# Two attention and mixture-of-experts layers, then two attention, convolution and feed-forward layers

A Trainium2 kernel in raw Bass, and a series of changes to it. Each change is traced through the code, then its result is given.

The kernel gives the tensor, scalar, vector and sync engines one program each and orders them with counting semaphores. The sync engine walks `plan` and streams weights through eight slabs, and each slab is reloaded only after the tensor engine has read its previous content. Matmul results pass through rings of PSUM banks: `ps_a` (two banks) is emptied by the scalar engine, `ps_v` (four) by the vector engine, and `a_full`, `a_free`, `v_full` and `v_free` count fills and releases. In `mixture`, each round gathers tokens into `xg` with the one-hot matrix `sg`, runs eight experts for each of four pairs, and adds the results back into `x` through `sgT`. A drain that carries an increment marks the points where an engine's earlier writes must have landed.

## The inputs

The reference program's inputs, by name, type and shape:

~~~text
x: float32 [1, 256, 1024]
positions: int32 [1, 256]
attn_norm: float32 [2, 1024]
w_in: float32 [2, 1024, 1960]
b_f: float32 [2, 8]
q_norm: float32 [2, 256]
w_uq: float32 [2, 256, 768]
kv_norm: float32 [2, 128]
w_ukv: float32 [2, 128, 1024]
fox_out_norm: float32 [2, 512]
mla_out_norm: float32 [2, 512]
w_o: float32 [2, 1024, 1024]
ffn_norm: float32 [2, 1024]
w_group: float32 [2, 1024, 8]
w_router: float32 [2, 1024, 32]
w_gate: float32 [2, 32, 1024, 256]
w_up: float32 [2, 32, 1024, 256]
w_down: float32 [2, 32, 256, 1024]
final_norm: float32 [1024]
w_in_2: float32 [2, 1024, 7168]
b_gate_2: float32 [2, 3072]
conv_w_2: float32 [2, 31, 1, 512]
conv_b_2: float32 [2, 512]
conv_ln_g_2: float32 [2, 512]
conv_ln_b_2: float32 [2, 512]
w_conv_out_2: float32 [2, 512, 1024]
lam_q1_2: float32 [2, 64]
lam_k1_2: float32 [2, 64]
lam_q2_2: float32 [2, 64]
lam_k2_2: float32 [2, 64]
diff_subln_g_2: float32 [2, 128]
w_diff_out_2: float32 [2, 512, 1024]
w_moba_out_2: float32 [2, 512, 1024]
w_o_2: float32 [2, 1024, 1024]
ln1_g_2: float32 [2, 1024]
ln1_b_2: float32 [2, 1024]
w_ff1_2: float32 [2, 1024, 4096]
b_ff1_2: float32 [2, 4096]
w_ff2_2: float32 [2, 4096, 1024]
b_ff2_2: float32 [2, 1024]
ln2_g_2: float32 [2, 1024]
ln2_b_2: float32 [2, 1024]
~~~

## The kernel

This version passes the check below. Parts that the changes do not touch are left out, as marked.

~~~python
import math
from contextlib import ExitStack
import concourse.bass as bass
from concourse import mybir
F32 = mybir.dt.float32
I32 = mybir.dt.int32
ALU = mybir.AluOpType
ACT = mybir.ActivationFunctionType
AX = mybir.AxisListType
P = 128
SEQ = 256
TT = SEQ // P
D = 1024
KD = D // P
DEPTH = 2
HEADS = 8
HD = 64
WIDTH = HEADS * HD
ROPE = 32
MLA_QK = HD + ROPE
IN_WIDTH = 1960
TAIL = IN_WIDTH - 3 * WIDTH
Q_RANK = 256
KV_RANK = 128
GROUPS = 8
PER_GROUP = 4
EXPERTS = GROUPS * PER_GROUP
D_EXPERT = 256
SLOTS = 64
PAIRS = GROUPS // 2
MAX_ROUNDS = SEQ // SLOTS
TAPS = 31
CONV_CH = 512
IN_COLS = 7168
D_FF = 4096
DIFF_V = 128
EPS1 = 1e-6
EPS2 = 1e-5
ALPHA = (2.0 * DEPTH) ** 0.25
NEG = -1e30
SLAB = 2048
SLABS = 8
BANK = 512
TWO_PI = 2 * math.pi
PI_A = 6.28125
PI_B = 0.0019353071693331003
PI_C = TWO_PI - PI_A - PI_B
PI_MAX = 3.1415925
ROUND = 12582912.0
CONST_PARTS = [("ident", 128), ("turn2", 128), ("turn1", 96), ("cos", 256), ("sin", 256), ("mask", 256),
               ("upto", 512), ("ones", 128), ("mean", 128), ("iota", 64), ("freq", 1), ("rev", 8)]
VEC_PARTS = [("attn_norm", 16), ("ffn_norm", 16), ("q_norm", 4), ("kv_norm", 2), ("fox_out_norm", 8),
             ("mla_out_norm", 8), ("diff_subln_g_2", 2), ("b_ff1_2", 64), ("b_gate_2", 48),
             ("conv_w_2", 2 * TAPS * 4), ("conv_b_2", 8), ("conv_ln_g_2", 8), ("conv_ln_b_2", 8)]
VEC_ROWS = 512
# ... lines 56 to 63 left out
    def __init__(self):
        self.n = 0
    def up(self, k=1):
        self.n += k
        return self.n
def build(nc, io, out):
    co, vo = offsets(CONST_PARTS), offsets(VEC_PARTS)
    ctx = ExitStack()
    with ctx:
        def sb(name, shape, dt=F32):
            return ctx.enter_context(nc.sbuf_tensor(name, shape, dt))[(slice(None),) * len(shape)]
        def sem(name):
            return ctx.enter_context(nc.semaphore(name))
# ... lines 77 to 93 left out
        ps_a = ctx.enter_context(nc.psum_tensor("ps_a", [P, 2, BANK], F32))
        ps_v = ctx.enter_context(nc.psum_tensor("ps_v", [P, 4, BANK], F32))
        ps_o = ctx.enter_context(nc.psum_tensor("ps_o", [P, 2, BANK], F32))
# ... lines 97 to 104 left out
        def const(name, n):
            return cst[:, co[name]:co[name] + n]
        def vec(name, i):
            at = vo[name] + i
            return vecs[:, at:at + 1]
# ... lines 110 to 203 left out
        gates_ready, gates_used, mT_ready = sem("gates_ready"), sem("gates_used"), sem("mT_ready")
        relu_ready, h_ready = sem("relu_ready"), sem("h_ready")
        x_final = sem("x_final")
        vecs_ready = sem("vecs_ready")
        rows_used = sem("rows_used")
        ff_read = sem("ff_read")
        moe = []
        for l in range(DEPTH):
            moe.append({n: sem(f"moe{l}_{n}") for n in (
                "a_full", "a_free", "v_full", "v_free", "sg_ready", "in_act", "in_dve", "h_ready", "down_done",
                "y_free", "ys_act", "ys_dve", "pe_done", "act_done", "dve_done")})
            moe[l]["full"] = [sem(f"moe{l}_full{i}") for i in range(SLABS)]
        A_IN, V_IN, V_OUT = 6, 8, 4
        PER_PAIR = 2 * PER_GROUP
        A_ROUND, V_ROUND = A_IN + PAIRS * PER_PAIR, V_IN + PAIRS * PER_PAIR + V_OUT
        def cols(w, a, n, kt=KD):
            return w[:, a:a + n].rearrange("(k p) n -> p k n", p=P), kt * n
        plan = []
        for l in range(DEPTH):
            w = io["w_in"][l]
            t0 = 3 * WIDTH
            plan += [cols(w, t0, 256), cols(w, t0 + 256, TAIL - 256)]
            plan += [cols(w, a, 256) for a in (WIDTH, WIDTH + 256, 0, 256, 2 * WIDTH, 2 * WIDTH + 256)]
            plan += [(io["w_uq"][l].rearrange("(k p) n -> p k n", p=P), 2 * 768),
                     (io["w_ukv"][l].rearrange("(k p) n -> p k n", p=P), 1024)]
# ... lines 229 to 232 left out
            plan += [cols(w, a, 256) for a in (512, 768, 0, 256)]
            plan += [cols(w, a, 256) for a in range(1024, 4096, 256)]
            plan += [cols(w, a, 256) for a in range(4096, IN_COLS, 256)]
            for n in ("w_diff_out_2", "w_moba_out_2", "w_conv_out_2"):
                plan += [cols(io[n][l], 512 * i, 512, 4) for i in range(2)]
            plan += [cols(io["w_o_2"][l], 256 * n, 256) for n in range(4)]
            plan += [cols(io["w_ff1_2"][l], 256 * n, 256) for n in range(16)]
            plan += [(io["w_ff2_2"][l][256 * n:256 * n + 256, :].rearrange("(k p) n -> p k n", p=P), 2048)
                     for n in range(16)]
        static0 = sum(not isinstance(i, int) for i in plan[:DEPTH * 15])
        LOAD_ROWS = 4 + 12 + 12 + 6 + 4
        slab_read = []
        STEPS = [(s, t, half) for s in range(2) for t in range(TT) for half in range(2)]
        FILL = [2, 1, 2, 1, 2, 1, 2, 1]
        block = ctx.enter_context(nc.Block())
        @block.tensor
        def _(pe):
            mm = nc.tensor.matmul
            na, nv, no, nslab = Tally(), Tally(), Tally(), Tally()
# ... lines 252 to 254 left out
            def bank_a():
                n = na.up()
                pe.wait_ge(a_free, n)
                return ps_a[:, (n - 1) % 2, :]
            def bank_v():
                n = nv.up()
                pe.wait_ge(v_free, n)
                return ps_v[:, (n - 1) % 4, :]
            def bank_o():
                n = no.up()
                pe.wait_ge(o_free, n)
                return ps_o[:, (n - 1) % 2, :]
            def slab(kt, n):
                q = nslab.up() - 1
                pe.wait_ge(slab_full[q % SLABS], 16 * (q // SLABS + 1))
                return slabs[:, q % SLABS, 0:kt * n].rearrange("p (k n) -> p k n", n=n)
            def read(full, n, count=1):
                slab_read.extend([(full, n)] * count)
            def turn(src, nk):
                pe.wait_ge(xs_ready, n_xs.up())
                for b in range(nk // 2):
                    bank = bank_v() if b % 2 else bank_a()
                    for kk in range(2):
                        for t in range(TT):
                            k = 2 * b + kk
                            last = nc.tensor.transpose(bank[:, kk * SEQ + t * P:kk * SEQ + (t + 1) * P],
                                                       src[:, t, k * P:(k + 1) * P], ident)
                    last.then_inc(v_full if b % 2 else a_full, 1)
                pe.wait_ge(xT_act, n_xa.up((nk // 2 + 1) // 2))
                pe.wait_ge(xT_dve, n_xv.up(nk // 4))
# ... lines 285 to 350 left out
            def halves(q, k):
                return lambda h: (q[HD * (h % 2):HD * (h % 2) + HD, h // 2, :],
                                  k[HD * (h % 2):HD * (h % 2) + HD, h // 2, :])
# ... lines 354 to 442 left out
            def mixture(l):
# ... lines 444 to 463 left out
                with pe.Fori(0, rounds) as r:
                    a, v = Tally(), Tally()
                    def take_a():
                        n = a.up()
                        pe.wait_ge(m["a_free"], r * A_ROUND + n)
                        return ps_a[:, (n - 1) % 2, :]
                    def take_v():
                        n = v.up()
                        pe.wait_ge(m["v_free"], r * V_ROUND + n)
                        return ps_v[:, (n - 1) % 4, :]
                    pe.wait_ge(m["sg_ready"], r + 1)
                    for k in range(KD):
                        bank = take_v() if k % 2 else take_a()
                        for u in range(TT):
                            last = mm(bank, xs[:, u, k * P:(k + 1) * P], sg[:, u, :],
                                      start=(u == 0), stop=(u == TT - 1))
                        last.then_inc(m["v_full" if k % 2 else "a_full"], 1)
                    for e in range(PER_GROUP):
                        bank = take_v() if e >= 2 else take_a()
                        for u in range(TT):
                            last = mm(bank, gl[:, u, e:e + 1].broadcast_to([P, P]), sg[:, u, :],
                                      start=(u == 0), stop=(u == TT - 1))
                        last.then_inc(m["v_full" if e >= 2 else "a_full"], 1)
                    for b in range(2):
                        bank = take_v()
                        for i in range(2):
                            for t in range(TT):
                                pair = 2 * b + i
                                last = nc.tensor.transpose(bank[:, i * SEQ + t * P:i * SEQ + (t + 1) * P],
                                                           sg[:, t, pair * P:(pair + 1) * P], ident)
                        last.then_inc(m["v_full"], 1)
                    with pe.Fori(0, PAIRS) as p:
                        c = r * PAIRS + p
                        def expert_slab(n):
                            pe.wait_ge(m["full"][n % SLABS], c * (16 * (3 * PER_PAIR // SLABS)) + 16 * (n // SLABS + 1))
                            return slabs[:, n % SLABS, :]
                        def down(j):
                            if j == 0:
                                pe.wait_ge(m["y_free"], c * 2 + 2)
                            w = expert_slab(3 * j + 2).rearrange("p (k n) -> p k n", k=2)
                            pe.wait_ge(m["h_ready"], c * PER_PAIR + j + 3)
                            g, e = j // PER_GROUP, j % PER_GROUP
                            for n in range(2):
                                for k in range(2):
                                    last = mm(ps_o[g * SLOTS:(g + 1) * SLOTS, n, :], hm[:, j % 2, k, :],
                                              w[:, k, n * BANK:(n + 1) * BANK],
                                              start=(e == 0 and k == 0), stop=(e == PER_GROUP - 1 and k == 1),
                                              skip_group_check=True)
                            last.then_inc(m["down_done"], 1)
                        pe.wait_ge(m["in_act"], (r + 1) * A_IN)
                        pe.wait_ge(m["in_dve"], (r + 1) * V_IN)
                        for j in range(PER_PAIR):
                            g = j // PER_GROUP
                            for what in range(2):
                                w = expert_slab(3 * j + what).rearrange("p (k n) -> p k n", k=KD)
                                if what:
                                    pe.wait_ge(m["v_free"], r * V_ROUND + p * PER_PAIR + V_IN + j + 1)
                                    bank = ps_v[:, j % 4, :]
                                else:
                                    pe.wait_ge(m["a_free"], r * A_ROUND + p * PER_PAIR + A_IN + j + 1)
                                    bank = ps_a[:, j % 2, :]
                                for f in range(2):
                                    for k in range(KD):
                                        last = mm(bank[:, f * SLOTS:(f + 1) * SLOTS], w[:, k, f * P:(f + 1) * P],
                                                  xg[:, k, bass.ds(p * P + g * SLOTS, SLOTS)],
                                                  start=(k == 0), stop=(k == KD - 1))
                                last.then_inc(m["v_full" if what else "a_full"], 1)
                            if j:
                                down(j - 1)
                        down(PER_PAIR - 1)
                    pe.wait_ge(m["ys_act"], (r + 1) * PAIRS)
                    pe.wait_ge(m["ys_dve"], (r + 1) * PAIRS)
                    for t in range(TT):
                        for n in range(2):
                            i = 2 * t + n
                            pe.wait_ge(m["v_free"], r * V_ROUND + V_IN + PAIRS * PER_PAIR + i + 1)
                            for pair in range(PAIRS):
                                last = mm(ps_v[:, i, :], sgT[:, pair, t * P:(t + 1) * P],
                                          ys[:, pair, n * BANK:(n + 1) * BANK],
                                          start=(pair == 0), stop=(pair == PAIRS - 1))
                            last.then_inc(m["v_full"], 1)
                pe.drain().then_inc(m["pe_done"], 1)
                pe.wait_ge(m["act_done"], 1)
                pe.wait_ge(m["dve_done"], 1)
            def mixer2(l):
                turn(x, KD)
                for _ in range(2):
                    features(a_full)
                for _ in range(2):
                    features(v_full)
                for q, k in ((qT, kT), (qB, kB)):
                    for _ in range(4):
                        features(a_full)
                    for _ in range(2):
                        tokens(xT)
                    pe.wait_ge(qk_raw, n_raw.up(4))
                    for y in (q, k):
                        for b in range(2):
                            bank = bank_v()
                            mm(bank, turn2, y[:, 2 * b:2 * b + 2, :], start=True, stop=True).then_inc(v_full, 1)
                pe.wait_ge(qk_ready, n_qk.up())
                pe.wait_ge(v_ready, n_v.up())
                def fill(g):
                    for _ in range(FILL[g]):
                        features(a_full)
                attention([halves(qT, kT), halves(qB, kB)], [(v1, DIFF_V, 2), (vB, HD, 1)], fill)
                pe.wait_ge(conv_sum, l + 1)
                bank = bank_v()
                for i in range(4):
                    last = mm(bank[:, 0:SEQ], mean_w, cv[:, i, :], start=(i == 0), stop=(i == 3))
                last.then_inc(v_full, 1)
                turn(oc, KD)
                for _ in range(4):
                    src = xT[:, 0:4, :] if _ < 2 else xT[:, 4:8, :]
                    features(v_full, 4, src, 512)
                pe.wait_ge(conv_sq, l + 1)
                bank = bank_v()
                for i in range(4):
                    last = mm(bank[:, 0:SEQ], mean_w, cv_sq[:, i, :], start=(i == 0), stop=(i == 3))
                last.then_inc(v_full, 1)
                pe.wait_ge(conv_ready, l + 1)
                for _ in range(2):
                    features(v_full, 4, cv, 512)
                pe.wait_ge(mT_ready, l + 1)
                for _ in range(4):
                    tokens(mT)
                turn(x, KD)
                for _ in range(16):
                    features(a_full)
                banks = [bank_v() for _ in range(4)]
                for i in range(16):
                    w = slab(2, D)
                    pe.wait_ge(h_ready, 16 * l + i + 1)
                    for t in range(TT):
                        for n in range(2):
                            for k in range(2):
                                last = mm(banks[2 * t + n], hT[:, 2 * i + k, t * P:(t + 1) * P],
                                          w[:, k, n * BANK:(n + 1) * BANK], start=(i == 0 and k == 0),
                                          stop=(i == 15 and k == 1))
                    last.then_inc(ff_read, 1)
                    read(ff_read, 16 * l + i + 1)
                pe.drain().then_inc(v_full, 4)
            pe.wait_ge(const_in, 16)
            pe.wait_ge(vec_rows_in, 16)
            bank = bank_v()
            for i in range(VEC_ROWS // P):
                last = nc.tensor.transpose(bank[:, i * P:(i + 1) * P], xs[:, 0, i * P:(i + 1) * P], ident)
            last.then_inc(v_full, 1)
            for l in range(DEPTH):
                mixer1(l)
                mixture(l)
            for l in range(DEPTH):
                mixer2(l)
        @block.scalar
        def _(act):
            f = nc.scalar.activation
            na = Tally()
            n_smax = Tally()
            def bank_a():
                n = na.up()
                act.wait_ge(a_full, n)
                return ps_a[:, (n - 1) % 2, :]
            def two(bank):
                return bank.rearrange("p (a b) -> p a b", b=SEQ)
            def turned(nk, gain):
                for b in range(0, nk // 2, 2):
                    bank = two(bank_a())
                    for kk in range(2):
                        k = 2 * b + kk
                        g = gain(k)
                        if g is None:
                            nc.scalar.copy(xT[:, k, :], bank[:, kk, :])
                        else:
                            f(xT[:, k, :], bank[:, kk, :], ACT.Copy, scale=g)
                        last = None
                    act.drain().then_inc(xT_act, 1)
                    act.sem_inc(a_free, 1)
            def attention(fill):
# ... lines 642 to 648 left out
                def copies(g):
                    _, t, _ = STEPS[g]
                    for blk in range(t + 1):
# ... lines 652 to 654 left out
                        if blk < t:
                            last.then_inc(a_free, 1)
                    last.then_inc(pt_ready, 1)
                    act.drain().then_inc(a_free, 1)
                exps(0)
                for g in range(len(STEPS)):
# ... lines 661 to 663 left out
                    fill(g)
            def mixer1(l):
                turned(KD, lambda k: vec("attn_norm", KD * l + k))
                nc.scalar.copy(k_rope[0:MLA_QK, :], bank_a()[0:MLA_QK, 0:SEQ]).then_inc(a_free, 1)
                for b in range(2):
                    nc.scalar.copy(kT[:, 2 * b:2 * b + 2, :], two(bank_a())).then_inc(a_free, 1)
                for b in range(2):
                    nc.scalar.mul(qT[:, 2 * b:2 * b + 2, :], two(bank_a()), HD ** -0.5).then_inc(a_free, 1)
                act.wait_ge(f_arg_ready, l + 1)
                f(fl, fn, ACT.Exp)
                act.drain()
                f(fl, fl, ACT.Ln, bias=1.0).then_inc(f_log_ready, 1)
                bank = two(bank_a())
                for k in range(2):
                    last = f(cT[:, k, :], bank[:, k, :], ACT.Copy, scale=vec("q_norm", 2 * l + k))
                last.then_inc(xT_act, 1)
                act.drain().then_inc(a_free, 1)
                act.wait_ge(rope_ready, 2)
                for pair in range(HEADS // 2):
                    nc.scalar.mul(qM[0:MLA_QK, 2 * pair:2 * pair + 2, :], two(bank_a())[0:MLA_QK],
                                  MLA_QK ** -0.5).then_inc(qk_raw, 1)
                    act.drain().then_inc(a_free, 1)
                for pair in range(HEADS // 2):
                    nc.scalar.copy(kM[0:HD, 2 * pair:2 * pair + 2, :], two(bank_a())[0:HD]).then_inc(a_free, 1)
                act.drain().then_inc(qk_raw, 2)
                attention(lambda g: None)
                turned(KD, lambda k: vec("fox_out_norm", 4 * l + k) if k < 4 else vec("mla_out_norm", 4 * l + k - 4))
            def mixture(l):
                m = moe[l]
                turned(KD, lambda k: vec("ffn_norm", KD * l + k))
                act.wait_ge(route_arg, l + 1)
                f(ex, ex, ACT.Exp).then_inc(route_exp, 1)
                act.drain().then_inc(m["a_free"], 2)
                act.wait_ge(rounds_ready, l + 1)
                rounds = act.value_load(rounds_i[0:1, 0:1], min_val=1, max_val=MAX_ROUNDS)
                with act.Fori(0, rounds) as r:
                    for i in range(A_IN):
                        act.wait_ge(m["a_full"], r * A_ROUND + i + 1)
                        if i < 4:
                            f(xg[:, 2 * i, :], ps_a[:, i % 2, :], ACT.Copy,
                              scale=vec("ffn_norm", KD * l + 2 * i)).then_inc(m["in_act"], 1)
                        else:
                            nc.scalar.copy(gb[:, i - 4, :], ps_a[:, i % 2, :]).then_inc(m["in_act"], 1)
                        act.drain().then_inc(m["a_free"], 1)
                    with act.Fori(0, PAIRS) as p:
                        c = r * PAIRS + p
                        for j in range(PER_PAIR):
                            act.wait_ge(m["a_full"], r * A_ROUND + p * PER_PAIR + A_IN + j + 1)
                            act.wait_ge(m["h_ready"], c * PER_PAIR + j + 1)
                            f(silu_g[:, j % 2, :, :],
                              ps_a[:, j % 2, 0:2 * SLOTS].rearrange("p (f s) -> p f s", f=2),
                              ACT.Silu).then_inc(m["a_free"], 1)
                        act.wait_ge(m["down_done"], (c + 1) * PER_PAIR)
                        nc.scalar.copy(ys[:, bass.ds(p, 1), 0:BANK], ps_o[:, 0:1, :]).then_inc(m["ys_act"], 1)
                        act.drain().then_inc(m["y_free"], 1)
                act.drain().then_inc(m["act_done"], 1)
            def mixer2(l):
                turned(KD, lambda k: None)
                for b in range(2):
                    f(sig[:, 2 * b:2 * b + 2, :], two(bank_a()), ACT.Sigmoid).then_inc(a_free, 1)
                act.drain().then_inc(sig_ready, 1)
                for q, k in ((qT, kT), (qB, kB)):
                    for b in range(2):
                        nc.scalar.mul(q[:, 2 * b:2 * b + 2, :], two(bank_a()), HD ** -0.5).then_inc(a_free, 1)
                    for b in range(2):
                        nc.scalar.copy(k[:, 2 * b:2 * b + 2, :], two(bank_a())).then_inc(a_free, 1)
                    act.drain().then_inc(qk_raw, 4)
                act.wait_ge(lam_arg, l + 1)
                f(lam[:, 0:2], lam[:, 0:2], ACT.Exp).then_inc(lam_exp, 1)
                done = Tally()
                def fill(g):
                    for _ in range(FILL[g]):
                        bank = two(bank_a())
                        for i in range(2):
                            n = 2 * done.n + i
                            last = f(gates[:, n, :], bank[:, i, :], ACT.Sigmoid, bias=vec("b_gate_2", 24 * l + n))
                        last.then_inc(a_free, 1)
                        done.up()
                attention(fill)
                act.drain().then_inc(gates_ready, 1)
                turned(KD, lambda k: vec("diff_subln_g_2", l) if k < 4 else None)
                act.wait_ge(conv_norm, l + 1)
                for i in range(4):
                    last = f(cv[:, i, :], cd[:, i, :], ACT.Silu, bias=vec("conv_ln_b_2", 4 * l + i),
                             scale=vec("conv_ln_g_2", 4 * l + i))
                last.then_inc(conv_ready, 1)
                turned(KD, lambda k: None)
                for s in range(16):
                    bank = two(bank_a())
                    for i in range(2):
                        n = 2 * s + i
                        last = f(hT[:, n, :], bank[:, i, :], ACT.Relu, bias=vec("b_ff1_2", 32 * l + n))
                    last.then_inc(relu_ready, 1)
                    act.drain().then_inc(a_free, 1)
            act.sem_inc(a_free, 2)
            act.wait_ge(angle_ready, 1)
            f(rope_sin, rope_sin, ACT.Sin).then_inc(rope_ready, 1)
            f(rope_cos, rope_cos, ACT.Sin).then_inc(rope_ready, 1)
            act.wait_ge(vecs_ready, 1)
            for l in range(DEPTH):
                mixer1(l)
                mixture(l)
            for l in range(DEPTH):
                mixer2(l)
        @block.vector
        def _(ve):
            v_ = nc.vector
            nv, no = Tally(), Tally()
            n_probs = Tally()
            def bank_v():
                n = nv.up()
                ve.wait_ge(v_full, n)
                return ps_v[:, (n - 1) % 4, :]
            def bank_o():
                n = no.up()
                ve.wait_ge(o_full, n)
                return ps_o[:, (n - 1) % 2, :]
            def two(bank):
                return bank.rearrange("p (a b) -> p a b", b=SEQ)
            def over(a, n):
                return a.unsqueeze(2).broadcast_to([a.shape[0], a.shape[1], n])
            def along(a, n):
                return a.unsqueeze(1).broadcast_to([a.shape[0], n, a.shape[1]])
            def rsqrt(y, v, w):
# ... lines 788 to 795 left out
                ve.drain()
            def rms_scale():
                ve.drain()
                for t in range(TT):
                    v_.tensor_tensor_reduce(xs[:, t, :], x[:, t, :], x[:, t, :], 1.0 / D, EPS1, ALU.mult, ALU.add,
                                            ssq[:, t:t + 1])
                ve.drain()
                rsqrt(rstd[:, 0:TT], ssq[:, 0:TT], nt_a[:, 0:TT])
            def normed():
                rms_scale()
                for t in range(TT):
                    last = v_.tensor_scalar(xs[:, t, :], x[:, t, :], rstd[:, t:t + 1], None, ALU.mult)
                last.then_inc(xs_ready, 1)
            def turned(nk, gain):
                for b in range(1, nk // 2, 2):
                    bank = two(bank_v())
                    for kk in range(2):
                        k = 2 * b + kk
                        g = gain(k)
                        if g is None:
                            v_.tensor_copy(xT[:, k, :], bank[:, kk, :])
                        else:
                            v_.tensor_scalar(xT[:, k, :], bank[:, kk, :], g, None, ALU.mult)
                    ve.drain().then_inc(xT_dve, 1)
                    ve.sem_inc(v_free, 1)
# ... lines 821 to 858 left out
            def add_to_x(alpha):
                for n in range(4):
                    bank = two(bank_v())
                    v_.scalar_tensor_tensor(x[:, :, n * 256:(n + 1) * 256], x[:, :, n * 256:(n + 1) * 256], alpha,
                                            bank, ALU.mult, ALU.add).then_inc(v_free, 1)
                ve.drain()
# ... lines 865 to 918 left out
                def final(g):
                    s, t, half = STEPS[g]
                    if half:
                        scaled(s, t, s * WIDTH)
# ... lines 923 to 945 left out
            def mixture(l):
# ... lines 947 to 972 left out
                first_of_max(oh2, ig2, m2, PER_GROUP, w4, p1)
                v_.tensor_tensor(ex[:, :, GROUPS], m2, m1, ALU.subtract).then_inc(route_arg, 1)
                v_.tensor_copy(rk, bank_v()[:, 0:24]).then_inc(v_free, 1)
                ve.drain()
# ... lines 977 to 1004 left out
                with ve.Fori(0, rounds) as r:
                    for t in range(TT):
                        last = v_.tensor_tensor(sg[:, t, :].rearrange("p (g s) -> p g s", g=GROUPS),
                                                along(iota, GROUPS), over(posm[:, t, :], SLOTS), ALU.is_equal)
                    last.then_inc(m["sg_ready"], 1)
                    for i in range(V_IN):
                        ve.wait_ge(m["v_full"], r * V_ROUND + i + 1)
                        bank = ps_v[:, i % 4, :]
                        if i < 4:
                            k = 2 * i + 1
                            v_.tensor_scalar(xg[:, k, :], bank, vec("ffn_norm", KD * l + k), None,
                                             ALU.mult).then_inc(m["in_dve"], 1)
                        elif i < 6:
                            v_.tensor_copy(gb[:, i - 2, :], bank).then_inc(m["in_dve"], 1)
                        else:
                            v_.tensor_copy(sgT[:, 2 * (i - 6):2 * (i - 6) + 2, :], two(bank)).then_inc(m["in_dve"], 1)
                        ve.drain().then_inc(m["v_free"], 1)
                    with ve.Fori(0, PAIRS) as p:
                        c = r * PAIRS + p
                        ve.wait_ge(m["in_act"], (r + 1) * A_IN)
                        for j in range(PER_PAIR):
                            g, e = j // PER_GROUP, j % PER_GROUP
                            ve.wait_ge(m["v_full"], r * V_ROUND + p * PER_PAIR + V_IN + j + 1)
                            ve.wait_ge(m["a_free"], r * A_ROUND + p * PER_PAIR + A_IN + j + 3)
                            v_.tensor_tensor(hm[:, j % 2, :, :],
                                             ps_v[:, j % 4, 0:2 * SLOTS].rearrange("p (f s) -> p f s", f=2),
                                             silu_g[:, j % 2, :, :], ALU.mult).then_inc(m["v_free"], 1)
                            ve.drain()
                            v_.tensor_tensor(hm[:, j % 2, :, :], hm[:, j % 2, :, :],
                                             along(gb[:, e, bass.ds(p * P + g * SLOTS, SLOTS)], 2),
                                             ALU.mult).then_inc(m["h_ready"], 1)
                        ve.wait_ge(m["down_done"], (c + 1) * PER_PAIR)
                        v_.tensor_copy(ys[:, bass.ds(p, 1), BANK:D], ps_o[:, 1:2, :]).then_inc(m["ys_dve"], 1)
                        ve.drain().then_inc(m["y_free"], 1)
                    for t in range(TT):
                        for n in range(2):
                            i = 2 * t + n
                            ve.wait_ge(m["v_full"], r * V_ROUND + V_IN + PAIRS * PER_PAIR + i + 1)
                            xv = x[:, t, n * BANK:(n + 1) * BANK]
                            v_.tensor_tensor(xv, xv, ps_v[:, i, :], ALU.add).then_inc(m["v_free"], 1)
                    v_.tensor_scalar(posm, posm, -float(SLOTS), None, ALU.add)
                    ve.drain()
                ve.drain().then_inc(m["dve_done"], 1)
            def layer_norm(g, b):
                for t in range(TT):
                    for h in range(2):
                        v_.bn_stats(bn[:, t, h, :], x[:, t, h * 512:(h + 1) * 512])
                ve.drain()
                for t in range(TT):
                    v_.bn_aggr(mv[:, t, :], bn[:, t, :, :])
                ve.drain()
                v_.tensor_scalar(ssq[:, 0:TT], mv[:, :, 1], EPS2, None, ALU.add)
                ve.drain()
                rsqrt(rstd[:, 0:TT], ssq[:, 0:TT], nt_a[:, 0:TT])
                for t in range(TT):
                    v_.tensor_scalar(x[:, t, :], x[:, t, :], mv[:, t, 0:1], rstd[:, t:t + 1], ALU.subtract, ALU.mult)
                ve.drain()
                for t in range(TT):
                    v_.tensor_tensor(x[:, t, :], x[:, t, :], rows[:, g, :], ALU.mult)
                ve.drain()
                for t in range(TT):
                    last = v_.tensor_tensor(x[:, t, :], x[:, t, :], rows[:, b, :], ALU.add)
                return last
            def mixer2(l):
                lam_init = 0.8 - 0.6 * math.exp(-0.3 * l)
                v_.memset(hp[:, :, 0:TAPS - 1], 0.0)
                turned(KD, lambda k: None)
                ve.wait_ge(sig_ready, l + 1)
                for n in range(2):
                    v_.tensor_tensor(hp[:, 2 * n:2 * n + 2, TAPS - 1:], two(bank_v()), sig[:, 2 * n:2 * n + 2, :],
                                     ALU.mult).then_inc(v_free, 1)
                ve.drain()
                for i in range(2):
                    a = lam_rows[:, 2 * i, l * HD:(l + 1) * HD]
                    b = lam_rows[:, 2 * i + 1, l * HD:(l + 1) * HD]
# ... lines 1080 to 1144 left out
                for t in range(TT):
                    ot = o[:, t, :].rearrange("p (h d) -> p h d", h=4)
                    last = v_.tensor_tensor(ot, ot, over(rstd[:, 4 * t:4 * t + 4], DIFF_V), ALU.mult)
                last.then_inc(xs_ready, 1)
                v_.tensor_tensor(cd, cv, along(bank_v()[:, 0:SEQ], 4), ALU.subtract).then_inc(v_free, 1)
                ve.drain()
# ... lines 1151 to 1176 left out
                add_to_x(ALPHA)
                ve.wait_ge(rows_in, 16 + 80 * (l + 1))
                layer_norm(0, 1).then_inc(xs_ready, 1)
                turned(KD, lambda k: None)
                for s in range(16):
                    ve.wait_ge(relu_ready, 16 * l + s + 1)
                    y = hT[:, 2 * s:2 * s + 2, :]
                    v_.tensor_tensor(y, y, y, ALU.mult).then_inc(h_ready, 1)
                for t in range(TT):
                    for n in range(2):
                        xv = x[:, t, n * BANK:(n + 1) * BANK]
                        v_.scalar_tensor_tensor(xv, xv, ALPHA, bank_v(), ALU.mult, ALU.add).then_inc(v_free, 1)
                ve.drain()
                for t in range(TT):
                    v_.tensor_tensor(x[:, t, :], x[:, t, :], rows[:, 2, :], ALU.add)
                ve.drain()
                last = layer_norm(3, 4)
                ve.drain().then_inc(rows_used, 1)
                return last
            ve.sem_inc(v_free, 4)
            ve.sem_inc(o_free, 2)
            ve.wait_ge(const_in, 16)
            ve.wait_ge(small_in, 96)
            ang, turns = oc[:, 0, 0:SEQ], oc[:, 1, 0:SEQ]
            v_.tensor_copy(ang, pos_i)
            ve.drain()
            v_.tensor_scalar(ang, ang, freq, None, ALU.mult)
            ve.drain()
            for dst, quarter in ((rope_sin, 0.0), (rope_cos, 0.25)):
                v_.tensor_scalar(turns, ang, 1.0 / TWO_PI, quarter, ALU.mult, ALU.add)
                ve.drain()
# ... lines 1208 to 1218 left out
                    v_.tensor_scalar(dst, dst, math.pi / 2, None, ALU.add)
                    ve.drain()
                v_.tensor_scalar(dst, dst, PI_MAX, -PI_MAX, ALU.min, ALU.max)
                ve.drain()
            ve.sem_inc(angle_ready, 1)
            v_.tensor_copy(vecs, bank_v()).then_inc(v_free, 1)
            ve.drain().then_inc(vecs_ready, 1)
            ve.wait_ge(x_in, 16)
            for l in range(DEPTH):
                mixer1(l)
                mixture(l)
            rms_scale()
            ve.wait_ge(rows_in, 16)
            for t in range(TT):
                last = v_.scalar_tensor_tensor(x[:, t, :], x[:, t, :], rstd[:, t:t + 1], rows[:, 0, :],
                                               ALU.mult, ALU.mult)
            last.then_inc(xs_ready, 1)
            for l in range(DEPTH):
                last = mixer2(l)
                if l < DEPTH - 1:
                    ve.sem_inc(xs_ready, 1)
            ve.drain().then_inc(x_final, 1)
        @block.sync
        def _(sp):
            sp.dma_start(cst[:, :], io["consts"]).then_inc(const_in, 16)
            sp.dma_start(xs[:, 0, 0:VEC_ROWS].rearrange("p (a n) -> p a n", n=P),
                         io["vectors"].rearrange("(a p) n -> p a n", p=P)).then_inc(vec_rows_in, 16)
            sp.dma_start(x[:, :, :], io["x"][0].rearrange("(t p) d -> p t d", p=P)).then_inc(x_in, 16)
# ... lines 1247 to 1252 left out
            def experts(l, c, pair):
                m = moe[l]
                for n in range(3 * PER_PAIR):
                    j, what = n // 3, n % 3
                    if isinstance(c, int) and n < SLABS:
                        q = max(i for i in range(static.n) if i % SLABS == n)
                        sp.wait_ge(*slab_read[q])
                    else:
                        old, back = (n - SLABS, 0) if n >= SLABS else (n - SLABS + 3 * PER_PAIR, 1)
                        oj, ow = old // 3, old % 3
                        done = oj + 1 if ow == 2 else max(oj, 1)
                        sp.wait_ge(m["down_done"], (c - back) * PER_PAIR + done)
                    e = pair * PER_PAIR + j
                    if what < 2:
                        w = io[("w_gate", "w_up")[what]].rearrange("l e k n -> (l e k) n")
                        src = w[bass.ds((e + l * EXPERTS) * D, D), :].rearrange("(k p) n -> p k n", p=P)
                    else:
                        w = io["w_down"].rearrange("l e k n -> (l e k) n")
                        src = w[bass.ds((e + l * EXPERTS) * D_EXPERT, D_EXPERT), :].rearrange("(k p) n -> p k n", p=P)
                    sp.dma_start(slabs[:, n % SLABS, :].rearrange("p (k n) -> p k n", k=src.shape[1]),
                                 src).then_inc(m["full"][n % SLABS], 16)
            static = Tally()
            layer2 = 0
            for item in plan:
                if isinstance(item, int):
                    l = item
                    experts(l, 0, 0)
                    sp.wait_ge(rounds_ready, l + 1)
                    rounds = sp.value_load(rounds_i[0:1, 0:1], min_val=1, max_val=MAX_ROUNDS)
                    if l == 0:
                        sp.dma_start(routew[:, :, :],
                                     io["route_w"][1].rearrange("p (k n) -> p k n", k=KD)).then_inc(routew_in, 16)
                    with sp.Fori(1, rounds * PAIRS) as c:
                        experts(l, c, c % PAIRS)
                    sp.wait_ge(moe[l]["pe_done"], 1)
                    if l == DEPTH - 1:
                        sp.wait_ge(moe[l]["dve_done"], 1)
                        sp.wait_ge(moe[l]["act_done"], 1)
                        sp.dma_start(rows[:, 0, :], io["final_norm"].partition_broadcast(P)).then_inc(rows_in, 16)
                    continue
                src, n = item
                q = static.up() - 1
                if q >= SLABS:
                    sp.wait_ge(*slab_read[q - SLABS])
                per2 = (len(plan) - DEPTH - static0) // DEPTH
                if q >= static0 and (q - static0) % per2 == LOAD_ROWS:
                    l = (q - static0) // per2
                    sp.wait_ge(gates_used, l + 1)
                    for i, name in enumerate(("ln1_g_2", "ln1_b_2", "b_ff2_2", "ln2_g_2", "ln2_b_2")):
                        sp.dma_start(rows[:, i, :], io[name][l].partition_broadcast(P)).then_inc(rows_in, 16)
                sp.dma_start(slabs[:, q % SLABS, 0:n].rearrange("p (k n) -> p k n", k=src.shape[1]),
                             src).then_inc(slab_full[q % SLABS], 16)
            sp.wait_ge(x_final, 1)
            sp.dma_start(out[0].rearrange("(t p) d -> p t d", p=P), x[:, :, :]).then_inc(out_done, 16)
            sp.wait_ge(out_done, 16)
INPUTS = ["x", "positions", "w_in", "b_f", "w_uq", "w_ukv", "w_o", "w_gate", "w_up", "w_down", "final_norm",
          "w_in_2", "w_conv_out_2", "lam_q1_2", "lam_k1_2", "lam_q2_2", "lam_k2_2", "w_diff_out_2", "w_moba_out_2",
          "w_o_2", "ln1_g_2", "ln1_b_2", "w_ff1_2", "w_ff2_2", "b_ff2_2", "ln2_g_2", "ln2_b_2"]
def constants():
# ... lines 1312 to 1314 left out
    def put(name, v):
        c[:, co[name]:co[name] + v.shape[1]] = v
# ... lines 1317 to 1327 left out
    ang = np.arange(SEQ, dtype=np.float32)[None, :] * np.tile(inv, 4)[:, None]
# ... lines 1329 to 1335 left out
    put("iota", np.tile(np.arange(SLOTS, dtype=np.float32), (P, 1)))
    half = ROPE // 2
    f = np.zeros((P, 1), np.float32)
    f[HD:HD + ROPE, 0] = np.tile(np.float32(10000.0) ** (-np.arange(half, dtype=np.float32) / half), 2)
    put("freq", f)
    put("rev", np.tile(np.arange(GROUPS, 0, -1, dtype=np.float32), (P, 1)))
    return c
def kernel(**inputs):
# ... lines 1344 to 1355 left out
    io = {n: nc.dram_tensor(f"in_{n}", a.shape, mybir.dt.from_np(a.dtype), kind="ExternalInput").ap()
          for n, a in arrays.items()}
    out = nc.dram_tensor("out", (1, SEQ, D), F32, kind="ExternalOutput").ap()
# ... lines 1359 to 1362 left out
~~~

## The check

Each version is built for the chip and then run in the instruction-level simulator with its race detector on. The run must end, and the outputs must be finite and agree with the reference within bounds. A version can fail by a data race (a PSUM bank conflict among them), a semaphore race, a deadlock, NaN or inf, wrong values, a read of memory that it has not written, or a refusal by the build. The simulator fills memory that was never written with NaN and refuses most reads of bytes that still belong to an earlier tile.

## Change 1, to the kernel above

~~~diff
--- before.py
+++ after.py
@@ -510,8 +510,6 @@
                                               start=(e == 0 and k == 0), stop=(e == PER_GROUP - 1 and k == 1),
                                               skip_group_check=True)
                             last.then_inc(m["down_done"], 1)
-                        pe.wait_ge(m["in_act"], (r + 1) * A_IN)
-                        pe.wait_ge(m["in_dve"], (r + 1) * V_IN)
                         for j in range(PER_PAIR):
                             g = j // PER_GROUP
                             for what in range(2):
~~~

The change removes the tensor engine's waits on `in_act` and `in_dve` ahead of the expert loop in `mixture`. Two things are to be checked: whether the `a_free` waits that remain place the scalar engine's writes of `xg` before the first expert matmul reads them, and whether the `v_free` waits that remain do the same for the vector engine's writes of `xg`.

The scalar engine writes the even planes of `xg` at `i` = 0 to 3 of its `A_IN` loop, and every step ends in `act.drain().then_inc(m["a_free"], 1)`. That count starts at 2 and gains 6 + 32 = 38 = `A_ROUND` per round. The matmul at `p` = 0, `j` = 0 waits for `r * A_ROUND` + 7, so five steps of this round have drained. The Trainium skill's page "PSUM — Partial Sum Buffer" says that a drain waits until the engine is idle, so the four writes have landed.

The vector engine writes the odd planes at `i` = 0 to 3, with a drain and a `v_free` per step. The first matmul has `what` = 0 and no `v_free` wait of its own. Ahead of it stand eight `take_v` calls, the last waiting for `r * V_ROUND` + 8. The fifth call returns to bank 0, so at most four credits precede the releases; eight means four steps drained. `sgT`, which `in_dve` also covered, is read behind the `ys_dve` wait, raised after its copies. Every reader remains ordered.

Verdict: it passes the check.

Result: the version passed the check.

## Change 2, to the kernel above

~~~diff
--- before.py
+++ after.py
@@ -1019,9 +1019,9 @@
                         else:
                             v_.tensor_copy(sgT[:, 2 * (i - 6):2 * (i - 6) + 2, :], two(bank)).then_inc(m["in_dve"], 1)
                         ve.drain().then_inc(m["v_free"], 1)
+                    ve.wait_ge(m["in_act"], (r + 1) * A_IN)
                     with ve.Fori(0, PAIRS) as p:
                         c = r * PAIRS + p
-                        ve.wait_ge(m["in_act"], (r + 1) * A_IN)
                         for j in range(PER_PAIR):
                             g, e = j // PER_GROUP, j % PER_GROUP
                             ve.wait_ge(m["v_full"], r * V_ROUND + p * PER_PAIR + V_IN + j + 1)
~~~

The change moves the vector engine's wait on `in_act` from inside the loop over `PAIRS` to just before it, once per round. Two things are to be checked: whether one wait for `(r + 1) * A_IN` orders the scalar engine's writes of `gb` before the reads in every pair, and whether the scalar engine reaches that count without needing anything from the vector engine's pair loop.

The scalar engine writes planes 0 and 1 of `gb` at `i` = 4 and 5 of its `A_IN` loop, each copy carrying an `in_act` increment. The vector engine writes planes 2 and 3 itself and drains after each. That scalar loop adds six to `in_act` per round, so `(r + 1) * A_IN` is met when all six steps of round `r` are complete. The threshold contains `r` and not `p`: pairs 1 to 3 would ask for a count that pair 0 has already seen. The wait now precedes all four pairs on the same queue, so each read of `gb` follows it.

To post six, the scalar engine needs six `a_full`, hence six `take_a` calls. Their `a_free` credits are the initial 2 and the scalar engine's own releases. The tensor engine also needs `sg_ready`, raised before the vector engine's `V_IN` loop, and `take_v` credits, which were posted before the round or come from that loop. Both stand ahead of the moved wait. For `p` = 0 the wait keeps its place between the `V_IN` loop and the first `v_full` wait, so no circle arises.

Verdict: it passes the check.

Result: the version passed the check.

## Change 3, to the kernel above

~~~diff
--- before.py
+++ after.py
@@ -210,12 +210,20 @@
         moe = []
         for l in range(DEPTH):
             moe.append({n: sem(f"moe{l}_{n}") for n in (
-                "a_full", "a_free", "v_full", "v_free", "sg_ready", "in_act", "in_dve", "h_ready", "down_done",
-                "y_free", "ys_act", "ys_dve", "pe_done", "act_done", "dve_done")})
+                "a_full", "a_free", "v_full", "v_free", "t_full", "t_free", "sg_ready", "xp_ready", "in_act", "in_dve",
+                "hs_ready", "h_ready", "down_done", "y_free", "ys_act", "ys_dve", "pe_done", "act_done",
+                "dve_done", "turn_go")})
             moe[l]["full"] = [sem(f"moe{l}_full{i}") for i in range(SLABS)]
-        A_IN, V_IN, V_OUT = 6, 8, 4
+        A_IN, V_IN, V_OUT = 4, 7, 4
         PER_PAIR = 2 * PER_GROUP
         A_ROUND, V_ROUND = A_IN + PAIRS * PER_PAIR, V_IN + PAIRS * PER_PAIR + V_OUT
+        PAIR_SLABS = []
+        for j in range(PER_PAIR + 2):
+            if j < PER_PAIR:
+                PAIR_SLABS += [(j, 0), (j, 1)]
+            if j >= 2:
+                PAIR_SLABS.append((j - 2, 2))
+        SLAB_AT = {what: n for n, what in enumerate(PAIR_SLABS)}
         def cols(w, a, n, kt=KD):
             return w[:, a:a + n].rearrange("(k p) n -> p k n", p=P), kt * n
         plan = []
@@ -478,12 +486,13 @@
                             last = mm(bank, xs[:, u, k * P:(k + 1) * P], sg[:, u, :],
                                       start=(u == 0), stop=(u == TT - 1))
                         last.then_inc(m["v_full" if k % 2 else "a_full"], 1)
-                    for e in range(PER_GROUP):
-                        bank = take_v() if e >= 2 else take_a()
+                    bank = take_v()
+                    for g in range(GROUPS):
                         for u in range(TT):
-                            last = mm(bank, gl[:, u, e:e + 1].broadcast_to([P, P]), sg[:, u, :],
+                            last = mm(bank[SLOTS:P, g * PER_GROUP:(g + 1) * PER_GROUP],
+                                      sg[:, u, g * SLOTS:(g + 1) * SLOTS], gl[:, u, :],
                                       start=(u == 0), stop=(u == TT - 1))
-                        last.then_inc(m["v_full" if e >= 2 else "a_full"], 1)
+                    last.then_inc(m["v_full"], 1)
                     for b in range(2):
                         bank = take_v()
                         for i in range(2):
~~~

The change adds semaphores and slab-order tables, sets `A_IN` to 4 and `V_IN` to 7, and has the tensor engine put all gate values into one `ps_v` bank. Two things are to be checked: whether the vector engine's `V_IN` loop reads each bank as what was written there, filling `gb` and `sgT`, and whether `v_free` counts still guard the banks chosen by `j % 4`.

The tensor engine now fills seven `ps_v` banks ahead of the pair loop in each round: four `xg` sums, one gate bank, two transposes. The vector loop still decodes by `i`. At `i` = 4 it copies the gate bank into `gb[:, 2, :]`, at `i` = 5 the transposes of pairs 0 and 1 into `gb[:, 3, :]`, at `i` = 6 those of pairs 2 and 3 into `sgT[:, 0:2, :]`. `sgT[:, 2:4, :]` needed `i` = 7, which `V_IN` = 7 excludes. With `A_IN` = 4 the scalar branch `nc.scalar.copy(gb[:, i - 4, :], ps_a[:, i % 2, :])` is never taken, so planes 0 and 1 stay unfilled.

For the banks, seven takes end at bank 2, and expert `j` = 0 reuses bank 0 after four releases, one too few. The `in_dve` wait for seven covers that, and from `j` = 4 the counts match, so this place holds.

The experts then scale `hm` by unfilled planes of `gb`, and the closing matmuls contract the unfilled half of `sgT` into `x`. Both still hold what `mixer1` left there as `decay0` and `decay1`, with entries of `NEG` = -1e30, and such a contraction multiplies two of these factors, which overflows.

Verdict: it produces NaN or inf.

Result: the version produced NaN or inf.

~~~text
NonfiniteError: unnamed has 64512 nonfinite elements, 98.4375%
~~~
